# A change to a kernel

A Trainium2 kernel in Tile for eight cores. Each change is traced through the code before it is run; then its result is given, and at the end why.

## The inputs

From the reference program:

~~~python
D_MODEL = 1024
BATCH = 1
SEQ = 1024
DEPTH = 1
CHUNK = 64
N_MEM = 256
HEAD_DIM = 64
D_MIX = D_MODEL
FOX_HEADS = D_MIX // 2 // HEAD_DIM
CHK_HEADS = D_MIX // 2 // HEAD_DIM
D_FOX = FOX_HEADS * HEAD_DIM
D_CHK = CHK_HEADS * HEAD_DIM
LEFT_CHUNKS = 8
BAND = (LEFT_CHUNKS + 1) * CHUNK
MAX_REL = 128
N_REL = 2 * MAX_REL + 1
Q_BLOCK = 128
MEM_HEADS = 4
MEM_HEAD_DIM = D_MODEL // MEM_HEADS
D_FF = 4 * D_MODEL
EPS = 1e-6
D_IN = 3 * D_FOX + FOX_HEADS + 3 * D_CHK
kernel_name = 'hybrid_fox_chunkrel_memxattn_block'
_drawn_inputs = setup_float32
def setup_float32(seed: int = 0) -> dict:
    key = jax.random.key(0)
    ks = jax.random.split(key, 24)
    f32 = jnp.float32
    def w(k, shape, fan_in):
        return jax.random.normal(k, shape, f32) * fan_in ** -0.5
    def gain(k, n):
        return 1.0 + 0.05 * jax.random.normal(k, (DEPTH, n), f32)
    return {
        'x': jax.random.normal(ks[0], (BATCH, SEQ, D_MODEL), f32),
        'mem': jax.random.normal(ks[1], (BATCH, N_MEM, D_MODEL), f32),
        'w_in': w(ks[2], (DEPTH, D_MODEL, D_IN), D_MODEL),
        'b_fgt': 3.0 + 0.1 * jax.random.normal(ks[3], (DEPTH, FOX_HEADS), f32),
        'rel_bias': 0.2 * jax.random.normal(ks[4], (DEPTH, CHK_HEADS, N_REL), f32),
        'g_fox_out': gain(ks[5], D_FOX),
        'g_chk_out': gain(ks[6], D_CHK),
        'w_out': w(ks[7], (DEPTH, D_MIX, D_MODEL), D_MIX),
        'g_mix_pre': gain(ks[8], D_MODEL),
        'g_mix_post': gain(ks[9], D_MODEL),
        'g_mem_kv': gain(ks[10], D_MODEL),
        'w_mq': w(ks[11], (DEPTH, D_MODEL, D_MODEL), D_MODEL),
        'w_mk': w(ks[12], (DEPTH, D_MODEL, D_MODEL), D_MODEL),
        'w_mv': w(ks[13], (DEPTH, D_MODEL, D_MODEL), D_MODEL),
        'w_mo': w(ks[14], (DEPTH, D_MODEL, D_MODEL), D_MODEL),
        'g_mem_pre': gain(ks[15], D_MODEL),
        'g_mem_post': gain(ks[16], D_MODEL),
        'w_ff1': w(ks[17], (DEPTH, D_MODEL, D_FF), D_MODEL),
        'w_ff2': w(ks[18], (DEPTH, D_FF, D_MODEL), D_FF),
        'g_ff_pre': gain(ks[19], D_MODEL),
        'g_ff_post': gain(ks[20], D_MODEL),
    }
def setup_float32(seed=0):
    import zlib
    import numpy as np
    out = dict(_drawn_inputs(seed))
    spreads = {}
    factors = {}
    for name, (base, spread) in spreads.items():
        noise = np.random.default_rng([zlib.crc32(name.encode()), seed]).standard_normal(out[name].shape)
        drawn = base * np.exp(spread * noise) if base else spread * noise
        out[name] = __import__('jax').numpy.asarray(drawn.astype(out[name].dtype))
    for name, factor in factors.items():
        out[name] = (out[name] * factor).astype(out[name].dtype)
    return out
def setup_inputs():
    return {k: jnp.asarray(v).astype(jnp.bfloat16) for k, v in setup_float32(0).items()}
~~~

## The kernel

This version passes the check below. Lines that stand in the diff are not repeated here, as marked.

~~~python
import contextlib
import concourse.bass as bass
from concourse import mybir
from concourse.replica_groups import PhysicalAddress, get_dma_mask_from_physical, logical_to_physical_core_id
BF = mybir.dt.bfloat16
F32 = mybir.dt.float32
ACT = mybir.ActivationFunctionType
ALU = mybir.AluOpType
AX = mybir.AxisListType
EPS = 1e-6
NEG = -1e30
GROUPS = [list(range(8))]
def input_shard_spec():
    ab = ("core_a", "core_b")
    full = ("core_a", "core_b", "hbm")
    return {
        "mem": (None, "hbm", None),
        "w_mq": (None, None, ab),
        "w_mk": (None, None, ab),
        "w_mv": (None, None, ab),
        "w_mo": (None, ab, None),
        "rel_bias": (None, full, None),
        "b_fgt": (None, full),
    }
def kernel(tc, ins, outs):
    nc = tc.nc
    V, S, PE, G, SP = nc.vector, nc.scalar, nc.tensor, nc.gpsimd, nc.sync
    x = ins["x"][0]
    w_in = ins["w_in"][0].rearrange("(t p) c -> p t c", p=128)
    out = outs[0][0]
    S.preload_act_table_set("natural_log_exp_and_others")
    stack = contextlib.ExitStack()
    ET = mybir.EngineType
    with stack:
        stack.enter_context(tc.manual_schedule())
# ... lines 36 to 42 stand in the diff
            return big.tile(shape, dt, name=name, offset=off)
# ... lines 44 to 52 stand in the diff
        xs = [at(O_AB + 16 * K + 2 * K * i, [128, 1024], BF, "xt%d" % i) for i in range(8)]
        xT = at(O_AB, [128, 8, 1024], BF, "xT")
        for i in range(8):
            SP.dma_start(out=xs[i][:], in_=x[i * 128:(i + 1) * 128, :])
        gr = c([40, 128], BF, "gr")
        S.dma_start(out=gr[0:8, :], in_=ins["g_mix_pre"][0].rearrange("(t p) -> t p", p=128))
        trow = c([1, 257], BF, "trow")
        S.dma_start(out=trow[:], in_=ins["rel_bias"][0])
        pid = SP.partition_id()
        W = at(O_E, [128, 8, 386], BF, "W")
        for g in (0, 1, 2):
            SP.dma_start(out=W[:, :, g * 128:g * 128 + 64], in_=w_in[:, :, bass.ds(pid * 64 + g * 512, 64)])
            SP.dma_start(out=W[:, :, g * 128 + 64:g * 128 + 128], in_=w_in[:, :, bass.ds(pid * 64 + 1544 + g * 512, 64)])
            if g == 2:
                SP.dma_start(out=W[:, :, 384:385], in_=w_in[:, :, bass.ds(pid + 1536, 1)], allow_slow_non_contiguous=True)
        brow = c([128, 1], BF, "brow")
        SP.dma_start(out=brow[:], in_=ins["b_fgt"][0].partition_broadcast(128))
        epsc = c([128, 1], F32, "epsc")
        V.memset(epsc[:], EPS)
        ident = c([128, 128], BF, "ident")
        J = c([128, 128], BF, "J")
        Mf = c([128, 128], BF, "Mf")
        H4 = c([128, 128], BF, "H4")
        tri = c([128, 128], F32, "tri")
        ones = c([128, 128], F32, "ones")
        onec = c([128, 1], BF, "onec")
        o8 = c([128, 8], F32, "o8")
        ex = c([128, 9], F32, "ex")
        text = c([1, 400], BF, "text")
        gc = c([128, 8], F32, "gc")
        gc2 = c([128, 24], F32, "gc2")
        t256 = c([1, 1], F32, "t256")
        Hk = c([128, 256], BF, "Hk")
        ssq = c([128, 8], F32, "ssq")
        rs = c([128, 8], F32, "rs")
        dg = [c([128, 128], BF, "dg%d" % i) for i in range(6)]
        tdr = nc.dram_tensor("tdr", [1, 400], BF)
        o = O_T
        fqT = at(o, [128, 1024], BF, "fqT"); o += 2 * K
# ... lines 92 to 105 stand in the diff
        G.affine_select(out=ident[:], in_=ident[:], pattern=[[-1, 128]], compare_op=ALU.not_equal, fill=1.0, base=0, channel_multiplier=1)
        V.memset(text[:], 0.0)
        G.memset(J[:], 0.0)
        G.affine_select(out=J[:], in_=J[:], pattern=[[1, 128]], compare_op=ALU.not_equal, fill=1.0, base=-127, channel_multiplier=1)
        G.memset(Mf[:], 0.0)
        G.affine_select(out=Mf[:], in_=Mf[:], pattern=[[1, 128]], compare_op=ALU.is_ge, fill=NEG, base=-127, channel_multiplier=1)
        G.memset(H4[:], 0.0)
# ... lines 113 to 119 stand in the diff
            S.activation(out=o_, in_=o_, func=ACT.Exp, scale=-0.5)
        def sumsq(i):
            if i % 2 == 0 or i == 7:
                S.activation(out=junka[:], in_=xs[i][:], func=ACT.Square, scale=1.0 / 32, accum_out=ssq[:, i:i + 1])
            else:
                V.scalar_tensor_tensor(out=junkv[:], in0=xs[i][:], scalar=1.0 / 1024, in1=xs[i][:],
                                       op0=ALU.mult, op1=ALU.mult, accum_out=ssq[:, i:i + 1])
        def rsx(i):
            rsq(rs[:, i:i + 2], ssq[:, i:i + 2], epsc[:])
        def xpose(i):
            V.tensor_scalar(out=dg[i % 6][:], in0=ident[:], scalar1=rs[:, i:i + 1], scalar2=None, op0=ALU.mult)
            for h in range(2):
                tp = pl_()
                for d in range(4):
                    PE.matmul(tp[:, d * 128:(d + 1) * 128], lhsT=xs[i][:, (h * 4 + d) * 128:(h * 4 + d + 1) * 128], rhs=dg[i % 6][:], start=True, stop=True)
                tps[i, h] = tp
        tps = {}
        def xevac(i):
            for h in range(2):
                (S.copy if h else V.tensor_copy)(out=xT[:, h * 4:h * 4 + 4, i * 128:(i + 1) * 128], in_=tps[i, h][:].rearrange("p (t s) -> p t s", t=4))
        gps = plt()
        PE.transpose(gps[:, 0:8], gr[0:8, :], ident[0:8, 0:8])
        sumsq(0); sumsq(1)
        V.tensor_copy(t256[:], trow[0:1, 256:257])
        V.tensor_scalar(out=text[0:1, 0:257], in0=trow[:], scalar1=t256[:], scalar2=None, op0=ALU.subtract)
        V.tensor_copy(gc[:], gps[:, 0:8])
        G.dma_start(out=tdr[:, :], in_=text[:])
        rsx(0)
        sumsq(2); sumsq(3)
        xpose(0); xpose(1)
        rsx(2)
        xpose(2); xpose(3)
        sumsq(4); sumsq(5)
        xevac(0); xevac(1)
        sumsq(7)
        rsx(4)
        sumsq(6)
        xevac(2); xevac(3)
        xpose(4); xpose(5)
        rsx(6)
        xevac(4)
        xpose(6); xpose(7)
        xevac(5); xevac(6); xevac(7)
        G.dma_start(out=Hk[:], in_=bass.AP(tdr, 1, [[1, 128], [1, 256]]))
        gb = gc[:].unsqueeze(2)
        for g in range(3):
            w_ = 129 if g == 2 else 128
            G.tensor_tensor(out=W[:, :, g * 128:g * 128 + w_], in0=W[:, :, g * 128:g * 128 + w_], in1=gb.to_broadcast([128, 8, w_]), op=ALU.mult)
# ... lines 168 to 188 stand in the diff
        wmv = at(o, [128, 8, 256], BF, "wmv"); o += 4 * K
        wmq = at(o, [128, 8, 256], BF, "wmq"); o += 4 * K
        wmo = at(o, [128, 2, 1024], BF, "wmo"); o += 4 * K
        mT = at(o, [128, 8, 128], BF, "mT"); o += 2 * K
        kT = at(o, [128, 2, 128], BF, "kT"); o += 512
        vT = at(o, [128, 2, 128], BF, "vT"); o += 512
        wqT = at(o, [128, 2, 1024], BF, "wqT"); o += 4 * K
        assert o <= O_E + 32 * K
        ab = at(O_E + 32 * K, [128, 2048], BF, "ab")
        SP.dma_start(out=memt[:], in_=ins["mem"][0])
        for t_, nm in ((wmk, "w_mk"), (wmq, "w_mq"), (wmv, "w_mv"), (wmo, "w_mo")):
# ... lines 200 to 209 stand in the diff
        for nm in ("g_mix_post", "g_mem_post", "g_ff_pre", "g_ff_post"):
            t_ = c([128, 1024], BF, "b" + nm)
            SP.dma_start(out=t_[:], in_=ins[nm][0].partition_broadcast(128))
            grow[nm] = t_
        ffl = []
        ffo = [O_W1 + 8 * K * k for k in range(8)] + [O_E + 8 * K * k for k in range(4)] + [O_WO, O_WO + 8 * K, O_AB, O_AB + 8 * K]
        def ffload(k, after=None):
            t_ = at(ffo[k], [128, 4096], BF, "ff%d" % k)
            if k < 8:
                d = SP.dma_start(out=t_[:].rearrange("p (t n) -> p t n", t=8),
                                 in_=ins["w_ff1"][0].rearrange("(t p) n -> p t n", p=128)[:, :, k * 512:(k + 1) * 512])
            else:
                kk = k - 8
                d = SP.dma_start(out=t_[:].rearrange("p (a n) -> p a n", a=4),
                                 in_=ins["w_ff2"][0][kk * 512:(kk + 1) * 512, :].rearrange("(a p) n -> p a n", p=128))
            if len(ffl) >= 2:
                dep(d, ffl[-2][1], "pace")
            if after is not None:
                dep(d, after, "hold")
            ffl.append((t_, d))
        fl = c([128, 8], F32, "fl")
        def vproj(j0):
            ps = pl_()
            for k in range(2):
                j = j0 + k
                for t in range(8):
                    PE.matmul(ps[:, k * 256:k * 256 + 129], lhsT=xT[:, t, j * 128:(j + 1) * 128], rhs=W[:, t, 256:385],
# ... lines 237 to 243 stand in the diff
            for t in range(8):
                PE.matmul(ps[:], lhsT=W[:, t, g * 128:(g + 1) * 128], rhs=xT[:, t, cols], start=(t == 0), stop=(t == 7))
            if g == 0:
                V.tensor_scalar(out=cqT[0:64, cols], in0=ps[64:128, :], scalar1=0.125, scalar2=None, op0=ALU.mult)
                V.tensor_scalar(out=fqT[0:64, cols], in0=ps[0:64, :], scalar1=0.125, scalar2=None, op0=ALU.mult)
            else:
                S.copy(out=ckT[0:64, cols], in_=ps[64:128, :])
                S.copy(out=fkT[0:64, cols], in_=ps[0:64, :])
        bcol = c([128, 1], F32, "bcol")
        fb = c([128, 8], F32, "fb")
        fe = c([128, 8], F32, "fe")
        lf = c([128, 8], F32, "lf")
        nc8 = c([128, 8], F32, "nc8")
        def gate1():
            V.tensor_copy(bcol[:], brow[:])
            V.tensor_scalar(out=fb[:], in0=fl[:], scalar1=bcol[:], scalar2=None, op0=ALU.add)
            V.scalar_tensor_tensor(out=fe[:], in0=fb[:], scalar=-1.0, in1=fb[:], op0=ALU.mult, op1=ALU.max)
            S.activation(out=fe[:], in_=fe[:], func=ACT.Exp, scale=-1.0)
            S.activation(out=fe[:], in_=fe[:], func=ACT.Ln, bias=1.0)
        def gate2():
            V.scalar_tensor_tensor(out=lf[:], in0=fb[:], scalar=0.0, in1=fe[:], op0=ALU.min, op1=ALU.subtract)
            V.tensor_tensor_scan(out=ex[:, 1:9], data0=o8[:], data1=lf[:], initial=0.0, op0=ALU.mult, op1=ALU.add)
        def gate3():
            cps = pl_()
            PE.matmul(cps[:, 0:8], lhsT=tri[:], rhs=lf[:], start=True, stop=False)
            PE.matmul(cps[:, 0:8], lhsT=ones[:], rhs=ex[:, 0:8], start=False, stop=True)
            V.tensor_scalar(out=nc8[:], in0=cps[:, 0:8], scalar1=-1.0, scalar2=None, op0=ALU.mult)
            V.tensor_copy(zk[:, :, 64], nc8[:])
            V.tensor_tensor(out=nc8[:], in0=nc8[:], in1=zk[:, :, 64], op=ALU.subtract)
            V.tensor_copy(zk[:, :, 65], nc8[:])
            V.tensor_tensor(out=zk[:, :, 66], in0=nc8[:], in1=zk[:, :, 65], op=ALU.subtract)
        def gate4():
            for h in range(2):
                ps = pl_()
# ... lines 278 to 369 stand in the diff
            rsq(mss[:], mss[:], epsc[:])
            V.tensor_scalar(out=dg[0][:], in0=ident[:], scalar1=mss[:], scalar2=None, op0=ALU.mult)
        def mem1():
            gps = plt()
            PE.transpose(gps[:, 0:24], gr2[0:24, :], ident[0:24, 0:24])
            V.tensor_copy(gc2[:], gps[:, 0:24])
            for h in range(2):
                tp = pl_()
                for d in range(4):
                    dd_ = h * 4 + d
                    PE.matmul(tp[:, d * 128:(d + 1) * 128], lhsT=memt[:, dd_ * 128:(dd_ + 1) * 128], rhs=dg[0][:], start=True, stop=True)
                V.tensor_tensor(out=mT[:, h * 4:h * 4 + 4, :], in0=tp[:].rearrange("p (t s) -> p t s", t=4),
                                in1=gc2[:, h * 4:h * 4 + 4].unsqueeze(2).to_broadcast([128, 4, 128]), op=ALU.mult)
        def memkv(wt, dst):
            ps = pl_()
            for e in range(2):
                for t in range(8):
                    PE.matmul(ps[:, e * 128:(e + 1) * 128], lhsT=wt[:, t, e * 128:(e + 1) * 128], rhs=mT[:, t, :], start=(t == 0), stop=(t == 7))
            S.copy(out=dst[:].rearrange("p a b -> p (a b)"), in_=ps[:, 0:256])
        def memq(e):
            tp = plt()
            for d in range(8):
                PE.transpose(tp[:, d * 128:(d + 1) * 128], wmq[:, d, e * 128:(e + 1) * 128], ident[:])
            (S.copy if e else V.tensor_copy)(out=wqT[:, e, :], in_=tp[:])
        def memA(h):
            ps = pl_()
            for d in range(4):
                for e in range(2):
                    dd_ = h * 4 + d
                    PE.matmul(ps[:, d * 128:(d + 1) * 128], lhsT=wqT[:, e, dd_ * 128:(dd_ + 1) * 128], rhs=kT[:, e, :], start=(e == 0), stop=(e == 1))
            V.scalar_tensor_tensor(out=ab[:, h * 512:(h + 1) * 512].rearrange("p (t m) -> p t m", t=4), in0=ps[:].rearrange("p (t m) -> p t m", t=4), scalar=1.0 / 16,
                                   in1=gc2[:, 8 + h * 4:12 + h * 4].unsqueeze(2).to_broadcast([128, 4, 128]), op0=ALU.mult, op1=ALU.mult)
        def memB(hf):
            ps = pl_()
# ... lines 404 to 434 stand in the diff
                PE.matmul(ps[:, 0:w], lhsT=ident[:], rhs=src, start=True, stop=True)
# ... lines 436 to 545 stand in the diff
        def norm0(st, eps, name):
            ste = c([128, 1], F32, name + "e")
            V.tensor_tensor(out=ste[:], in0=st[:, 0:1], in1=eps, op=ALU.add)
            return ste
        def norm1(st, ste, name):
            rr = c([128, 1], F32, name)
            S.activation(out=rr[:], in_=st[:, 1:2], func=ACT.Ln, bias=ste[:])
            S.activation(out=rr[:], in_=rr[:], func=ACT.Exp, scale=-0.5)
            return rr
        def xpre(resb):
            tp = [pl_(), pl_()]
            for d in range(8):
                PE.matmul(tp[d // 4][:, (d % 4) * 128:(d % 4 + 1) * 128], lhsT=resb[:, d * 128:(d + 1) * 128], rhs=ident[:], start=(d % 4 == 0), stop=False)
            return tp
        def xposed(tp, tgt, rr, dst):
            S.activation(out=dd[:], in_=ident[:], func=ACT.Copy, scale=rr[:])
            for d in range(8):
                PE.matmul(tp[d // 4][:, (d % 4) * 128:(d % 4 + 1) * 128], lhsT=tgt[:, d * 128:(d + 1) * 128], rhs=dd[:], start=False, stop=(d % 4 == 3))
            V.tensor_copy(dst[:, 0:4, :], tp[0][:].rearrange("p (t s) -> p t s", t=4))
            S.copy(out=dst[:, 4:8, :], in_=tp[1][:].rearrange("p (t s) -> p t s", t=4))
        st1 = c([128, 2], F32, "st1")
        for hf in range(2):
            V.scalar_tensor_tensor(out=tt[:, H[hf]], in0=pf[hf][:], scalar=rf[:], in1=pc[:, H[hf]], op0=ALU.mult, op1=ALU.add)
            S.activation(out=junka[:, H[hf]], in_=tt[:, H[hf]], func=ACT.Square, scale=1.0 / 32, accum_out=st1[:, hf:hf + 1])
        tp1 = xpre(xo)
        warm(3, wo[:, 0, 0:512])
        ste = norm0(st1, epsc[:], "rr1")
        for hf in range(2):
            V.tensor_tensor(out=tg[:, H[hf]], in0=tt[:, H[hf]], in1=grow["g_mix_post"][:, H[hf]], op=ALU.mult)
        rr1 = norm1(st1, ste, "rr1")
        xposed(tp1, tg, rr1, x1T)
        m1 = c([128, 2], F32, "m1")
        for hf in range(2):
            V.scalar_tensor_tensor(out=x1[:, H[hf]], in0=tg[:, H[hf]], scalar=rr1[:], in1=xo[:, H[hf]], op0=ALU.mult, op1=ALU.add)
            S.activation(out=junka[:, H[hf]], in_=x1[:, H[hf]], func=ACT.Square, scale=1.0 / 32, accum_out=m1[:, hf:hf + 1])
# ... lines 581 to 587 stand in the diff
            pl = pl_()
            for d in range(8):
# ... lines 590 to 616 stand in the diff
        for k in range(12, 16):
            ffload(k)
        x2 = at(O_AB + 16 * K, [128, 1024], F32, "x2")
        x2T = at(O_AB + 20 * K, [128, 8, 128], BF, "x2T")
        aT = at(O_AB + 22 * K, [128, 32, 128], BF, "aT")
        tg3 = at(O_AB + 30 * K, [128, 1024], BF, "tg3")
        st2 = c([128, 2], F32, "st2")
        for hf in range(2):
            S.activation(out=junka[:, H[hf]], in_=pmo[hf][:], func=ACT.Square, scale=1.0 / 32, accum_out=st2[:, hf:hf + 1])
            V.tensor_tensor(out=tg2[:, H[hf]], in0=pmo[hf][:], in1=g2f[:, H[hf]], op=ALU.mult)
            if hf == 0:
                ste = norm0(st2, epsc[:], "rr2")
        warm(3, x1b[:, 0:512])
        rr2 = norm1(st2, ste, "rr2")
        xposed(tp2, tg2, rr2, x2T)
        for hf in range(2):
            V.scalar_tensor_tensor(out=x2[:, H[hf]], in0=pmo[hf][:], scalar=rr2[:], in1=grow["g_mem_post"][:, H[hf]], op0=ALU.mult, op1=ALU.mult)
        G.tensor_tensor(out=x2[:], in0=x2[:], in1=x1[:], op=ALU.add)
        m2 = c([128, 1], F32, "m2")
        S.activation(out=junka[:], in_=x2[:], func=ACT.Square, scale=1.0 / 32, accum_out=m2[:])
        e2 = c([128, 1], F32, "e2")
        V.tensor_scalar(out=e2[:], in0=m2[:], scalar1=EPS, scalar2=None, op0=ALU.add)
        V.tensor_tensor(out=e2[:], in0=e2[:], in1=e2[:], op=ALU.mult)
        V.tensor_scalar(out=e2[:], in0=e2[:], scalar1=EPS, scalar2=None, op0=ALU.mult)
        rls = [at(o_rl + 2 * K * k, [128, 512], F32, "rl%d" % k) for k in range(2)]
        for b in range(8):
            ps = pl_()
            for k in range(4):
                for d in range(8):
                    PE.matmul(ps[:, k * 128:(k + 1) * 128], lhsT=ffl[b][0][:, d * 512 + k * 128:d * 512 + (k + 1) * 128], rhs=x2T[:, d, :], start=(d == 0), stop=(d == 7))
            rl = rls[b % 2]
            S.activation(out=rl[:], in_=ps[:], func=ACT.Relu)
            V.tensor_tensor(out=aT[:, b * 4:(b + 1) * 4, :].rearrange("p a c -> p (a c)"), in0=rl[:], in1=ps[:], op=ALU.mult)
        py = [pl_(), pl_()]
        st3 = c([128, 2], F32, "st3")
        oall = at(O_W1, [128, 8, 1024], BF, "oall")
        G.memset(oall[:], 0.0)
        with tc.collective(replica_groups=GROUPS, shared_outs=[oall[:]], sems=2) as cc:
            order = [(f, hf) for f in range(24) for hf in range(2)] + [(f, hf) for hf in range(2) for f in range(24, 32)]
            for f, hf in order:
                PE.matmul(py[hf][:], lhsT=aT[:, f, :], rhs=ffl[8 + f // 4][0][:, (f % 4) * 1024 + hf * 512:(f % 4) * 1024 + (hf + 1) * 512],
                          start=(f == 0), stop=(f == 31))
            for hf in range(2):
                S.activation(out=junka[:, H[hf]], in_=py[hf][:], func=ACT.Square, scale=1.0 / 32, accum_out=st3[:, hf:hf + 1])
                V.tensor_tensor(out=tg3[:, H[hf]], in0=py[hf][:], in1=grow["g_ff_post"][:, H[hf]], op=ALU.mult)
                if hf == 0:
                    ste = norm0(st3, e2[:], "rr3")
            rr3 = norm1(st3, ste, "rr3")
            for hf in range(2):
                V.scalar_tensor_tensor(out=ob[:, H[hf]], in0=tg3[:, H[hf]], scalar=rr3[:], in1=x2[:, H[hf]], op0=ALU.mult, op1=ALU.add)
            for arm in tc.SwitchCoreId([ET.Pool], n=256):
                rank = arm.logical % 8
                if rank == 0:
                    cc.wait_entry_barrier(synchronizes=[oall[:]])
                    for hf in range(2):
                        cc.wait_inc(cc.sems[hf], 80, acquire=[oall[:, :, H[hf]]])
                else:
                    root = logical_to_physical_core_id(arm.logical - rank, arm.node_id_4)
                    pa_ = PhysicalAddress.from_phys(root, node_id=arm.node_id_4)
                    for hf in range(2):
                        cc.remote_dma(oall[:, rank, H[hf]], ob[:, H[hf]], remote_sem=cc.sems[hf], pid=pa_.pnc, routing_id=pa_.rid,
                                      dma_engine_mask=get_dma_mask_from_physical(arm.pa.phys, root))
        rows = out.rearrange("(r p) n -> p r n", p=128)
        SP.dma_start(out=rows[:, 0, :], in_=ob[:])
        for hf in range(2):
            SP.dma_start(out=rows[:, 1:8, H[hf]], in_=oall[:, 1:8, H[hf]])
~~~

## The check

Each version is built for the chip and then run in the instruction-level simulator with its race detector on. The run must end, and the outputs must be finite and agree with the reference within bounds. A version can fail by a data race, a semaphore race, a deadlock, NaN or inf, wrong values, a read of memory that it has not written, or a refusal by the build. The simulator fills memory that was never written with NaN and refuses most reads of bytes that still belong to an earlier tile. Tile gives a tile its slot at its first write; tiles of one tag take their slots in the order in which the code first writes them, while other ready work may be reordered; a deadlock over slots is found when the kernel is built. The race detector takes semaphore waits and drains, with what follows from them, as order. Queue order serves between TensorE's matmuls and transposes, except in the row-tile case below; on another engine it does not order a compute instruction's write after an earlier compute instruction's read, whatever the distance. It also counts as data races, when nothing orders them, two engines on one PSUM bank and 32-partition quadrant, reads included; two matmuls from different row tiles of one tiling mode into one bank and quadrant; and two Pool instructions in which different Q7 cores both read or both write the same 16 partitions, the cores being counted from each operand's start partition. A wait on an engine's compute instruction covers its earlier compute instructions. Most reads of SBUF or PSUM bytes last written under another tensor's name are refused, padding included.

## Change 1, to the kernel above

~~~diff
--- before.py
+++ after.py
@@ -36,7 +36,15 @@
         pool = lambda name, bufs=1, **kw: stack.enter_context(tc.tile_pool(name=name, bufs=bufs, **kw))
         cst = pool("cst")
         big = pool("big")
-        psl = pool("psl", bufs=8, space=bass.MemoryType.PSUM)
+        PS = {}
+        pstack = contextlib.ExitStack()
+        stack.push(pstack)
+        def psum(**kinds):
+            pstack.close()
+            PS.clear()
+            for nm, (bufs, key) in kinds.items():
+                PS[key] = (nm, pstack.enter_context(tc.tile_pool(name=nm, bufs=bufs, space=bass.MemoryType.PSUM, reuse_waits="tile")))
+        psum(pse=(8, 1))
         K = 1024
         O_AB, O_E, O_WO, O_W1, O_T = 0, 32 * K, 68 * K, 84 * K, 148 * K
         def at(off, shape, dt, name):
@@ -44,9 +52,11 @@
         def c(shape, dt, name):
             return cst.tile(shape, dt, name=name)
         def pl_():
-            return psl.tile([128, 512], F32, name="pl")
+            return PS[1][1].tile([128, 512], F32, name="pl")
         def plt():
-            return psl.tile([128, 1024], BF, name="plt", tag="pl")
+            return PS[1][1].tile([128, 1024], BF, name="plt", tag="pl")
+        def pl2():
+            return PS[2][1].tile([128, 1024], F32, name="pl2")
         def dep(a, b, why):
             tc.add_manual_dep(a.ins, b.ins.name,
                               mybir.DependencyInfo(mybir.DependencyClass.Sync, mybir.DependencyReason.DATA), reason=why)
@@ -92,14 +102,13 @@
         fkT = at(o, [128, 1024], BF, "fkT"); o += 2 * K
         cqT = at(o, [128, 1024], BF, "cqT"); o += 2 * K
         ckT = at(o, [128, 1024], BF, "ckT"); o += 2 * K
-        va = at(o, [128, 8, 4, 64], BF, "va"); o += 4 * K
+        va = at(o, [128, 8, 2, 64], BF, "va"); o += 2 * K
         zk = at(o, [128, 8, 67], BF, "zk"); o += 1152
-        junkv = at(o, [128, 1024], BF, "junkv")
-        o_ys = o; o += 2 * K
-        rcs = [at(o + 2 * K * k, [128, 512], F32, "rc%d" % k) for k in range(2)]; o += 4 * K
-        pts = [at(o + K * k, [128, 512], BF, "pt%d" % k) for k in range(6)]; o += 6 * K
-        yf = at(o, [128, 12, 128], BF, "yf"); o += 3 * K
-        yc = at(o, [128, 12, 128], BF, "yc"); o += 3 * K
+        o_p = o = O_T + 12 * K; o += 12 * K
+        junkv = at(o_p, [128, 1024], BF, "junkv")
+        ysr = at(o, [128, 2, 8, 64], BF, "ysr"); o += 2 * K
+        yr = at(o, [128, 2, 8, 64], BF, "yr"); o += 2 * K
+        yT = at(o, [128, 2, 4, 128], BF, "yT"); o += 2 * K
         pc = at(o, [128, 1024], F32, "pc"); o += 4 * K
         junka = at(o, [128, 1024], BF, "junka"); o += 2 * K
         G.memset(ident[:], 0.0)
@@ -113,7 +122,7 @@
         G.memset(H4[64:128, 64:128], NEG)
         G.memset(tri[:], 1.0)
         G.affine_select(out=tri[:], in_=tri[:], pattern=[[1, 128]], compare_op=ALU.is_ge, fill=0.0, base=0, channel_multiplier=-1)
-        G.memset(ckT[64:65, :], -1.0)
+        G.memset(ckT[64:65, :], 0.0)
         G.memset(cqT[64:65, :], 0.0)
         def rsq(o_, i_, eps, scale=1.0):
             S.activation(out=o_, in_=i_, func=ACT.Ln, bias=eps, scale=scale)
@@ -168,21 +177,17 @@
         G.memset(Hk[0:64, 0:64], NEG)
         G.memset(o8[:], 1.0)
         G.memset(ex[:], 0.0)
-        G.memset(va[:, :, 1::2, :], 1.0)
         G.memset(ones[:], 1.0)
         G.memset(zk[:], 0.0)
         G.memset(fkT[64:96, :], 0.0)
         G.memset(fqT[64:96, :], 1.0)
-        G.memset(fqT[96:97, :], 0.0)
-        G.memset(fkT[96:97, :], -1.0)
         G.memset(onec[:], 1.0)
         g2f = c([128, 1024], BF, "g2f")
         gr2 = c([40, 128], BF, "gr2")
         for k, nm in enumerate(["g_mem_kv", "g_mem_pre"]):
             SP.dma_start(out=gr2[k * 8:(k + 1) * 8, :], in_=ins[nm][0].rearrange("(t p) -> t p", p=128))
         for m, nm in enumerate(["g_fox_out", "g_chk_out"]):
-            SP.dma_start(out=gr2[16 + 4 * m:20 + 4 * m, :].rearrange("s (a p) -> s a p", a=2),
-                         in_=ins[nm][0].rearrange("(a s p) -> s a p", a=2, s=4))
+            SP.dma_start(out=gr2[16 + 4 * m:20 + 4 * m, :], in_=ins[nm][0].rearrange("(t p) -> t p", p=128))
         o = O_E + 6400
         memt = at(o, [128, 1024], BF, "memt"); o += 2 * K
         wmk = at(o, [128, 8, 256], BF, "wmk"); o += 4 * K
@@ -200,10 +205,7 @@
             SP.dma_start(out=t_[:], in_=ins[nm][0].rearrange("(t p) c -> p t c", p=128))
         wo = at(O_WO, [128, 8, 1024], BF, "wo")
         wsrc = ins["w_out"][0]
-        for m in range(2):
-            for a in range(2):
-                SP.dma_start(out=wo[a * 64:(a + 1) * 64, m * 4:(m + 1) * 4, :],
-                                           in_=wsrc[m * 512 + a * 256:m * 512 + (a + 1) * 256, :].rearrange("(s p) n -> p s n", p=64))
+        SP.dma_start(out=wo[:], in_=wsrc.rearrange("(s p) n -> p s n", p=128))
         xo = c([128, 1024], BF, "xo")
         SP.dma_start(out=xo[:], in_=x[bass.ds(pid * 128, 128), :])
         grow = {}
@@ -237,7 +239,7 @@
                               start=(t == 0), stop=(t == 7))
             pv = ps[:].rearrange("p (k c) -> p k c", k=2)
             S.copy(out=fl[:, j0:j0 + 2], in_=pv[:, :, 128])
-            S.copy(out=va[:, j0:j0 + 2, 0::2, :], in_=pv[:, :, 0:128].rearrange("p k (a c) -> p k a c", a=2))
+            S.copy(out=va[:, j0:j0 + 2, :, :], in_=pv[:, :, 0:128].rearrange("p k (a c) -> p k a c", a=2))
         def qkproj(g, h):
             cols = slice(h * 512, (h + 1) * 512)
             ps = pl_()
@@ -278,92 +280,70 @@
                 for k in range(4):
                     PE.matmul(ps[0:67, k * 128:(k + 1) * 128], lhsT=zk[:, 4 * h + k, :], rhs=ident[:], start=True, stop=True)
                 S.copy(out=fkT[64:67, h * 512:(h + 1) * 512], in_=ps[64:67, :])
-        mxf = c([128, 8], BF, "mxf")
-        mxc = c([128, 8], BF, "mxc")
-        mx2 = c([128, 16, 2], BF, "mx2")
-        def rowmax(mx, t, base, n, qt, kt, kk, extra):
-            cuts = [(0, n)] if n <= 512 else [(0, n - 512), (n - 512, n)]
-            for i, (c0, c1) in enumerate(cuts):
-                ps = pl_()
+        psum(pss=(2, 2), pso=(4, 1))
+        ptp = [at(o_p + 2 * K * k, [128, 1024], BF, "pq%d" % k) for k in range(3)]
+        ptt = [at(o_p + 6 * K + 2 * K * k, [128, 1024], BF, "pt%d" % k) for k in range(3)]
+        nmx = {k: c([128, 8], F32, "nmx" + k) for k in "fc"}
+        den = {k: c([128, 8], F32, "den" + k) for k in "fc"}
+        cnt = {"p": 0, "t": 0}
+        live = {}
+        accs = {}
+        def lo_of(kind, t):
+            return max(0, t - 4) if kind == "c" else 0
+        def smx(kind, t):
+            lo = lo_of(kind, t)
+            n = (t + 1 - lo) * 128
+            if kind == "c":
+                qt, kt, kk = cqT, ckT, 65
+                extra = [(n - 128, Hk[:, 0:128])]
+                if t >= 1:
+                    extra.append((n - 256, Hk[:, 128:256]))
+                if t >= 4:
+                    extra.append((0, H4[:]))
+            else:
+                qt, kt, kk = fqT, fkT, 67
+                extra = [(n - 128, Mf[:])]
+            ps = pl2()
+            for c0 in range(0, n, 512):
+                c1 = min(n, c0 + 512)
                 ex_ = [e for e in extra if c0 <= e[0] < c1]
-                PE.matmul(ps[:, 0:c1 - c0], lhsT=qt[0:kk, t * 128:(t + 1) * 128], rhs=kt[0:kk, base + c0:base + c1], start=True, stop=not ex_)
+                PE.matmul(ps[:, c0:c1], lhsT=qt[0:kk, t * 128:(t + 1) * 128], rhs=kt[0:kk, lo * 128 + c0:lo * 128 + c1], start=True, stop=not ex_)
                 for q, e in enumerate(ex_):
-                    PE.matmul(ps[:, e[0] - c0:e[0] - c0 + 128], lhsT=e[1], rhs=J[:], start=False, stop=(q == len(ex_) - 1))
-                dst = mx[:, t:t + 1] if len(cuts) == 1 else mx2[:, t + (8 if mx is mxc else 0), i:i + 1]
-                V.reduce_max(out=dst, in_=ps[:, 0:c1 - c0], axis=AX.X)
-            if t == 7:
-                a = 12 if mx is mxc else 4
-                V.reduce_max(out=mx[:, 4:8], in_=mx2[:, a:a + 4, :], axis=AX.X)
-        def fmax(t):
-            n = (t + 1) * 128
-            rowmax(mxf, t, 0, n, fqT, fkT, 97, [(n - 128, Mf[:])])
-        def cmax(t):
-            lo = max(0, t - 4)
-            n = (t + 1 - lo) * 128
-            extra = [(n - 128, Hk[:, 0:128])]
-            if t >= 1:
-                extra.append((n - 256, Hk[:, 128:256]))
-            if t >= 4:
-                extra.append((0, H4[:]))
-            rowmax(mxc, t, lo * 128, n, cqT, ckT, 65, extra)
-        def mrow(mx, dst, row, g):
-            ps = pl_()
-            for k in range(4):
-                t = 4 * g + k
-                PE.matmul(ps[:, k * 128:(k + 1) * 128], lhsT=mx[:, t:t + 1].to_broadcast([128, 128]), rhs=ident[:], start=True, stop=True)
-            S.copy(out=dst[row:row + 1, g * 512:(g + 1) * 512], in_=ps[row:row + 1, :])
-        DIAG = [[(0, 0, 512, 0)], [(1, 128, 512, 0), (3, 384, 512, 384)], [(2, 256, 512, 0)]]
-        FSL = {0: DIAG, 1: [[(j, 0, 512, 0)] for j in range(4)] + [[(j + 4, a, b, p) for (j, a, b, p) in s_] for s_ in DIAG]}
-        CSL = {0: DIAG, 1: [[(3, 0, 512, 0)], [(4, 0, 512, 0)], [(2, 0, 384, 0), (0, 0, 128, 384)],
-                            [(5, 128, 512, 0), (7, 384, 512, 384)], [(1, 0, 256, 0), (6, 256, 512, 256)]]}
-        npt = [0]
-        accs = {}
-        queue = []
-        def slot(kind, g, n):
-            sl = (CSL if kind == "c" else FSL)[g]
-            q0 = g * 512
-            ps = pl_()
-            tot = 0
-            for (j, a, b, p) in sl[n]:
-                adds = []
-                for t in range(4 * g + a // 128, 4 * g + b // 128):
-                    m = None
-                    if kind == "f":
-                        if t == j:
-                            m = Mf[:]
-                    elif t == j:
-                        m = Hk[:, 0:128]
-                    elif t == j + 1:
-                        m = Hk[:, 128:256]
-                    elif t == j + 4:
-                        m = H4[:]
-                    if m is not None:
-                        adds.append((t * 128 - q0 - a + p, m))
-                kt, qt, kk = (ckT, cqT, 65) if kind == "c" else (fkT, fqT, 97)
-                PE.matmul(ps[:, p:p + b - a], lhsT=kt[0:kk, j * 128:(j + 1) * 128], rhs=qt[0:kk, q0 + a:q0 + b], start=True, stop=not adds)
-                for i, (o_, m) in enumerate(adds):
-                    PE.matmul(ps[:, o_:o_ + 128], lhsT=J[:], rhs=m, start=False, stop=(i == len(adds) - 1))
-                tot = max(tot, p + b - a)
-            pt = pts[npt[0] % 6]
-            npt[0] += 1
-            S.activation(out=pt[:, 0:tot], in_=ps[:, 0:tot], func=ACT.Exp)
-            queue.append((kind, g, n, pt))
-        def pv():
-            kind, g, n, pt = queue.pop(0)
-            sl = (CSL if kind == "c" else FSL)[g]
-            if n == 0:
+                    PE.matmul(ps[:, e[0]:e[0] + 128], lhsT=e[1], rhs=J[:], start=False, stop=(q == len(ex_) - 1))
+            V.reduce_max(out=nmx[kind][:, t:t + 1], in_=ps[:, 0:n], axis=AX.X, negate=True)
+            p = ptp[cnt["p"] % 3]
+            cnt["p"] += 1
+            S.activation(out=p[:, 0:n], in_=ps[:, 0:n], func=ACT.Exp, bias=nmx[kind][:, t:t + 1], accum_out=den[kind][:, t:t + 1])
+            live[kind, t] = p
+        def ptr(kind, t, eng=None):
+            nb = t + 1 - lo_of(kind, t)
+            p = live[kind, t]
+            pt = ptt[cnt["t"] % 3]
+            cnt["t"] += 1
+            cuts = [(0, nb)] if nb <= 5 else [(0, nb // 2), (nb // 2, nb)]
+            for i, (b0, b1) in enumerate(cuts):
+                tp = plt()
+                for b in range(b0, b1):
+                    PE.transpose(tp[:, (b - b0) * 128:(b - b0 + 1) * 128], p[:, b * 128:(b + 1) * 128], ident[:])
+                e = (S.copy if i else V.tensor_copy) if len(cuts) == 2 else (S.copy if eng == "s" else V.tensor_copy)
+                e(out=pt[:, b0 * 128:b1 * 128], in_=tp[:, 0:(b1 - b0) * 128])
+            live[kind, t] = pt
+        def ppv(kind, t, last=False):
+            lo = lo_of(kind, t)
+            nb = t + 1 - lo
+            g = t // 4
+            if (kind, g) not in accs:
                 accs[kind, g] = pl_()
             acc = accs[kind, g]
-            v0 = 2 if kind == "c" else 0
-            for i, (j, a, b, p) in enumerate(sl[n]):
-                PE.matmul(acc[:, a:b], lhsT=va[:, j, v0:v0 + 2, :].rearrange("p a c -> p (a c)"), rhs=pt[:, p:p + b - a],
-                          start=(n == 0 and i == 0), stop=(n == len(sl) - 1 and i == len(sl[n]) - 1))
-            if n == len(sl) - 1:
-                rc = rcs[g]
-                p0 = 64 if kind == "c" else 0
-                S.activation(out=rc[0:64, :], in_=acc[64:128, :], func=ACT.Ln)
-                S.activation(out=rc[0:64, :], in_=rc[0:64, :], func=ACT.Exp, scale=-1.0)
-                return V.tensor_tensor(out=ys[p0:p0 + 64, g * 512:(g + 1) * 512], in0=acc[0:64, :], in1=rc[0:64, :], op=ALU.mult)
+            a = 1 if kind == "c" else 0
+            pt = live[kind, t]
+            for b in range(nb):
+                PE.matmul(acc[:, (t % 4) * 64:(t % 4 + 1) * 64], lhsT=pt[:, b * 128:(b + 1) * 128], rhs=va[:, lo + b, a, :], start=(b == 0), stop=(b == nb - 1))
+            if last:
+                s_ = slice(4 * g, 4 * g + 4)
+                V.reciprocal(out=den[kind][:, s_], in_=den[kind][:, s_])
+                V.tensor_tensor(out=ysr[:, a, s_, :], in0=acc[:, 0:256].rearrange("p (t d) -> p t d", t=4),
+                                in1=den[kind][:, s_].unsqueeze(2).to_broadcast([128, 4, 64]), op=ALU.mult)
         def mem0():
             mss = c([128, 1], F32, "mss")
             S.activation(out=junka[:], in_=memt[:], func=ACT.Square, scale=1.0 / 32, accum_out=mss[:])
@@ -404,31 +384,28 @@
             for e in range(2):
                 PE.matmul(ps[:], lhsT=vT[:, e, :], rhs=wmo[:, e, hf * 512:(hf + 1) * 512], start=(e == 0), stop=(e == 1))
             S.copy(out=ab[:, 1024 + hf * 512:1024 + (hf + 1) * 512], in_=ps[:])
-        ys = at(o_ys, [128, 1024], BF, "ys")
         AB = at(O_AB, [128, 8, 2048], BF, "AB")
-        def wofold(r):
-            G.tensor_tensor(out=wo[:, r, :], in0=wo[:, r, :], in1=gc2[:, 16 + r:17 + r].to_broadcast([128, 1024]), op=ALU.mult)
-        def a2a(p0, dst, sem):
-            n = 0
-            for b in range(2):
-                n += cc.remote_dma_broadcast_einops(dst[b * 64:(b + 1) * 64, 4 - 4 * b:12 - 4 * b, :], ys[p0:p0 + 64, :], remote_sem=sem, rearrange="R p (S f) -> S p R f")
-            return n
-        sqf = c([128, 4, 128], BF, "sqf")
-        sqc = c([128, 4, 128], BF, "sqc")
         H = [slice(0, 512), slice(512, 1024)]
-        def sidesq(y, sq, m):
-            S.activation(out=sq[:], in_=y[:, 4:8, :], func=ACT.Square)
-            p2 = pl_()
+        def side_t(a):
+            tp = plt()
             for s_ in range(4):
-                PE.matmul(p2[:, 0:1], lhsT=sq[:, s_, :], rhs=onec[:], start=(s_ == 0), stop=(s_ == 3))
-            rr = c([128, 1], F32, "rmix%d" % m)
-            rsq(rr[:], p2[:, 0:1], epsc[:], scale=1.0 / 512)
+                PE.transpose(tp[:, s_ * 128:(s_ + 1) * 128], yr[:, a, 2 * s_:2 * s_ + 2, :].rearrange("p r d -> p (r d)"), ident[:])
+            for k in range(2):
+                V.tensor_tensor(out=yT[:, a, 2 * k:2 * k + 2, :], in0=tp[:, k * 256:(k + 1) * 256].rearrange("p (s q) -> p s q", s=2),
+                                in1=gc2[:, 16 + 4 * a + 2 * k:18 + 4 * a + 2 * k].unsqueeze(2).to_broadcast([128, 2, 128]), op=ALU.mult)
+        def side_r(a):
+            sm = c([128, 1], F32, "sm%d" % a)
+            S.activation(out=junka[:, 0:512], in_=yr[:, a, :, :].rearrange("p r d -> p (r d)"), func=ACT.Square, accum_out=sm[:])
+            rr = c([128, 1], F32, "rmix%d" % a)
+            rsq(rr[:], sm[:], epsc[:], scale=1.0 / 512)
             return rr
-        def side(y, m, hf):
-            po = pl_()
-            for s_ in range(4):
-                last = PE.matmul(po[:], lhsT=y[:, 4 + s_, :], rhs=wo[:, m * 4 + s_, H[hf]], start=(s_ == 0), stop=(s_ == 3))
-            return po, last
+        def side_m(a):
+            po = [pl_(), pl_()]
+            for k in range(2):
+                for hf in range(2):
+                    for s_ in (2 * k, 2 * k + 1):
+                        first = PE.matmul(po[hf][:], lhsT=yT[:, a, s_, :], rhs=wo[:, a * 4 + s_, H[hf]], start=(s_ == 0), stop=(s_ == 3))
+            return po, first
         def warm(n, src, w=512):
             ps = pl_()
             for _ in range(n):
@@ -436,110 +413,96 @@
         qkproj(0, 0)
         qkproj(1, 0)
         qkproj(0, 1)
-        cmax(0); cmax(1)
+        smx("c", 3)
         qkproj(1, 1)
-        cmax(2); cmax(3)
+        smx("c", 2)
         mem0()
         vproj(0)
         vproj(2)
-        mrow(mxc, cqT, 64, 0)
+        ptr("c", 3)
+        smx("c", 1)
         vproj(4)
-        slot("c", 0, 0)
-        cmax(4)
         vproj(6)
-        slot("c", 0, 1)
+        ptr("c", 2, "s")
+        smx("c", 0)
+        ppv("c", 3)
+        gate1()
         mem1()
-        gate1()
-        cmax(5)
-        slot("c", 0, 2)
-        pv()
+        smx("c", 4)
+        ptr("c", 1)
+        ppv("c", 2)
+        gate2()
         memkv(wmk, kT)
-        pv()
-        gate2()
-        cmax(6)
+        smx("c", 5)
+        ptr("c", 0, "s")
+        ppv("c", 1)
+        gate3()
         memq(0)
-        pv()
-        gate3()
-        cmax(7)
+        smx("c", 6)
+        ptr("c", 4)
+        ppv("c", 0, last=True)
         memq(1)
         memkv(wmv, vT)
-        mrow(mxc, cqT, 64, 1)
+        gate4()
+        smx("c", 7)
+        ptr("c", 5, "s")
+        ppv("c", 4)
         memA(0); memA(1)
-        gate4()
         memB(0); memB(1)
         coll = contextlib.ExitStack()
-        cc = coll.enter_context(tc.collective(replica_groups=GROUPS, shared_outs=[AB[:], yf[:], yc[:]], sems=3))
+        cc = coll.enter_context(tc.collective(replica_groups=GROUPS, shared_outs=[AB[:], yr[:]], sems=3))
         nAB = cc.remote_dma_broadcast_einops(AB[:], ab[:], remote_sem=cc.sems[0], repeat="R p f -> S p R f")
-        slot("c", 1, 0)
-        fmax(0); fmax(1)
-        slot("c", 1, 1)
-        pv()
-        fmax(2)
-        slot("c", 1, 2)
-        pv()
-        fmax(3)
-        slot("c", 1, 3)
-        pv()
-        fmax(4)
-        mrow(mxf, fqT, 96, 0)
-        slot("c", 1, 4)
+        def a2a(a, sem):
+            return cc.remote_dma_broadcast_einops(yr[:, a, :, :], ysr[:, a, :, :].rearrange("p t d -> p (t d)"), remote_sem=sem, rearrange="R p (S f) -> S p R f")
+        smx("f", 7)
+        ptr("c", 6)
+        ppv("c", 5)
+        smx("f", 6)
+        ptr("c", 7, "s")
+        ppv("c", 6)
+        smx("f", 5)
+        ptr("f", 7)
+        ppv("c", 7, last=True)
+        nC = a2a(1, cc.sems[1])
         ffload(0)
-        pv()
-        fmax(5)
-        pv()
-        for r in (4, 5, 6, 7):
-            wofold(r)
-        nC = a2a(64, yc, cc.sems[1])
-        for r in range(4):
-            wofold(r)
         G.tensor_tensor(out=g2f[:], in0=grow["g_mem_post"][:], in1=grow["g_ff_pre"][:], op=ALU.mult)
-        slot("f", 0, 0)
-        fmax(6)
-        slot("f", 0, 1)
-        pv()
-        fmax(7)
-        slot("f", 0, 2)
-        pv()
-        mrow(mxf, fqT, 96, 1)
-        pv()
+        for t in (4, 3, 2, 1, 0):
+            smx("f", t)
+            ptr("f", t + 2)
+            ppv("f", t + 3, last=(t == 1))
         cc.wait_inc(cc.sems[0], nAB, acquire=[AB[:]])
-        cc.wait_inc(cc.sems[1], nC, acquire=[yc[:]])
-        slot("f", 1, 0)
-        slot("f", 1, 1)
-        slot("f", 1, 2)
-        for n in range(3, 7):
-            pv()
-            slot("f", 1, n)
-        pv()
-        rc_ = sidesq(yc, sqc, 1)
-        pcs = [side(yc, 1, hf)[0] for hf in range(2)]
-        pv()
+        cc.wait_inc(cc.sems[1], nC, acquire=[yr[:, 1, :, :]])
+        ptr("f", 1)
+        ppv("f", 2)
+        ptr("f", 0)
+        ppv("f", 1)
+        ppv("f", 0, last=True)
+        nF = a2a(0, cc.sems[2])
+        cc.wait_inc(cc.sems[2], nF, acquire=[yr[:, 0, :, :]])
+        side_t(1)
+        rc_ = side_r(1)
+        pcs, _ = side_m(1)
         V.tensor_scalar(out=pc[:, H[0]], in0=pcs[0][:], scalar1=rc_[:], scalar2=None, op0=ALU.mult)
-        fin = pv()
         S.activation(out=pc[:, H[1]], in_=pcs[1][:], func=ACT.Copy, scale=rc_[:])
-        nF = a2a(0, yf, cc.sems[2])
-        cc.wait_inc(cc.sems[2], nF, acquire=[yf[:]])
         coll.close()
+        psum(psl=(8, 1))
         o = O_T
         x1 = at(o, [128, 1024], F32, "x1"); o += 4 * K
         tt = at(o, [128, 1024], F32, "tt"); o += 4 * K
         tg = at(o, [128, 1024], BF, "tg"); o += 2 * K
         x1b = at(o, [128, 1024], BF, "x1b"); o += 2 * K
-        o = O_T + 12 * K + 1152 + 2 * K
+        o = o_p
         o_rl = o
         pm = at(o, [128, 1024], BF, "pm"); o += 2 * K
         pmT = at(o, [128, 8, 128], BF, "pmT"); o += 2 * K
         tg2 = at(o, [128, 1024], BF, "tg2"); o += 2 * K
         x1T = at(o, [128, 8, 128], BF, "x1T"); o += 2 * K
         ob = at(o, [128, 1024], BF, "ob"); o += 2 * K
-        warm(5, wo[:, 0, 0:512])
-        rf = sidesq(yf, sqf, 0)
-        pf = []
-        for hf in range(2):
-            p_, fop = side(yf, 0, hf)
-            pf.append(p_)
-            if hf == 0:
-                fops = [fop]
+        warm(3, wo[:, 0, 0:512])
+        side_t(0)
+        rf = side_r(0)
+        pf, fop = side_m(0)
+        fops = [fop]
         for k in range(1, 12):
             ffload(k, after=fops[0] if k == 1 else None)
         dd = c([128, 128], BF, "dd")
@@ -581,7 +544,7 @@
         r1 = norm1(m1, norm0(m1, epsc[:], "r1"), "r1")
         G.tensor_tensor(out=x1b[:], in0=x1[:], in1=grow["g_ff_pre"][:], op=ALU.mult)
         mx = c([128, 4], F32, "mx")
-        den = c([128, 4], F32, "den")
+        mden = c([128, 4], F32, "mden")
         dh = [c([128, 128], BF, "dh%d" % h) for h in range(4)]
         pmo = []
         def mlog(h):
@@ -590,27 +553,35 @@
                 PE.matmul(pl[:, 0:256], lhsT=x1T[:, d, :], rhs=AB[:, h * 2:(h + 1) * 2, d * 128:(d + 1) * 128], start=(d == 0), stop=(d == 7))
             V.reduce_max(out=mx[:, h:h + 1], in_=pl[:, 0:256], axis=AX.X)
             V.tensor_scalar(out=mx[:, h:h + 1], in0=mx[:, h:h + 1], scalar1=r1[:], scalar2=-1.0, op0=ALU.mult, op1=ALU.mult)
-            S.activation(out=pm[:, h * 256:(h + 1) * 256], in_=pl[:, 0:256], func=ACT.Exp, scale=r1[:], bias=mx[:, h:h + 1], accum_out=den[:, h:h + 1])
+            S.activation(out=pm[:, h * 256:(h + 1) * 256], in_=pl[:, 0:256], func=ACT.Exp, scale=r1[:], bias=mx[:, h:h + 1], accum_out=mden[:, h:h + 1])
         def mlog2(h):
-            V.reciprocal(out=den[:, h:h + 1], in_=den[:, h:h + 1])
-            V.tensor_scalar(out=dh[h][:], in0=ident[:], scalar1=den[:, h:h + 1], scalar2=None, op0=ALU.mult)
-        def mpv(h):
+            V.reciprocal(out=mden[:, h:h + 1], in_=mden[:, h:h + 1])
+            V.tensor_scalar(out=dh[h][:], in0=ident[:], scalar1=mden[:, h:h + 1], scalar2=None, op0=ALU.mult)
+        def mtr(h):
             tp = pl_()
             for r in range(2):
                 PE.matmul(tp[:, r * 128:(r + 1) * 128], lhsT=pm[:, (2 * h + r) * 128:(2 * h + r + 1) * 128], rhs=dh[h][:], start=True, stop=True)
             S.copy(out=pmT[:, 2 * h:2 * h + 2, :], in_=tp[:, 0:256].rearrange("p (t s) -> p t s", t=2))
+        def mpv(h):
             if not pmo:
                 pmo.extend([pl_(), pl_()])
             for hf in range(2):
                 for r in (2 * h, 2 * h + 1):
                     PE.matmul(pmo[hf][:], lhsT=pmT[:, r, :], rhs=AB[:, r, 1024 + hf * 512:1024 + (hf + 1) * 512], start=(r == 0), stop=(r == 7))
-        for h in range(4):
-            mlog(h)
-            if h:
-                mlog2(h - 1)
+        mlog(0)
+        mlog(1)
+        mlog2(0)
+        mlog(2)
+        mlog2(1)
+        mlog(3)
+        mtr(0)
+        mlog2(2)
+        mtr(1)
         mpv(0)
         mlog2(3)
+        mtr(2)
         mpv(1)
+        mtr(3)
         mpv(2)
         tp2 = xpre(x1b)
         mpv(3)
~~~

### Trace

1. Hunks in order.
   - `psl` (8 banks) becomes `psum(...)`, which closes the old PSUM pool and opens new ones: `pse` (8 x 1 bank), `pss` (2) plus `pso` (4), `psl` (8). `pl2` is [128,1024] F32.
   - SBUF map: `va` loses its ones columns; `ys`, `rcs`, `yf`, `yc` go; `ysr`, `yr`, `yT` come; `junkv` moves to `o_p`.
   - Memsets: `ckT` row 64 becomes 0, and the row-96 lines go.
   - Loads: `gr2` rows 16 to 23 and `wo` take plain channel order. `vproj` writes the narrower `va`.
   - Attention: `smx`, `ptr`, `ppv` replace `rowmax`, `mrow`, `slot`, `pv`.
   - `wofold` goes; `side_t`, `side_r`, `side_m` and a one-call `a2a` come.
   - The schedule, `den` renamed `mden`, and `mtr` split from `mpv`.

2. PSUM space. `pl2` is 4096 bytes per partition, 2 banks; 2 x 2 + 4 x 1 = 8, the Trainium skill's bank count. Does a tile outlive its pool? `gps` and every `tps` are evacuated by `xevac(7)` before `pss` opens. `pcs` is read by the two writes of `pc` before `coll.close()` and `psum(psl=...)`. The collective opens and closes inside the `pss`/`pso` span. `pl_` looks up `PS[1]` at call time, so `qkproj` and `gate3` use `pso`. Nothing crosses.

3. SBUF map. 4 x 2 KiB, `va` 8x2x64x2 = 2 KiB, `zk` 1152: 11.125 KiB, under `o_p` = O_T+12K. `ptp` fills 12 to 18K, `ptt` 18 to 24K, `ysr` 24 to 26, `yr` 26 to 28, `yT` 28 to 30, `pc` to 34, `junka` to 36K; the old end was 37.125K. `cst` loses two 1 KiB tiles and gains a few columns, so total space falls. The later `pm`..`ob` cover 12 to 22K, over `pq`/`pt` only; `x1`..`x1b` cover 0 to 12K. `ysr`, still a DMA source late, is under none of them.

4. Score pieces in `smx`. For t=7 fox: lo=0, n=1024, pieces 0:512 and 512:1024, one bank each; `Mf` at 896 goes to the second. For c, t=4: n=640; `H4` at 0 and Hk's second half at 384 fall in bank one, Hk's first at 512 in bank two. For c, t=0: n=128, one extra. Each bank has one start matmul covering its whole range, then adds. The operand order `lhsT=e[1], rhs=J` is that of the old query-row `rowmax`, so mask orientation holds.

5. Removed max rows. Fox used kk=97 with row 96; now kk=67 covers rows 0 to 66. `fqT[64:96]` is 1.0 and `fkT[64:67]` comes from `gate4`, which stands before `smx("f", 7)`. Chunk row 64 is 0 times 0. The max now enters as `bias=nmx` after `negate=True`, in F32, giving exp(s - max); the per-query cumulative gate cancels in the softmax. The diagonal keeps every maximum finite. No NaN arises.

6. Could VectorE's `reduce_max` and ScalarE's Exp read one bank together? The Exp takes `nmx[kind][:, t:t + 1]`, which the reduce writes, so Tile orders them. Both may read PSUM by the Trainium skill's page on PSUM, and `accum_out` is F32 in SBUF.

7. Rotation of `ptp` (3 buffers). Order c3→0, c2→1, c1→2, c0→0. `ptr("c",3)` precedes c0's `smx`. c4→1 follows `ptr("c",2)`; c5→2 follows `ptr("c",1)`. In the middle, f7→2 follows `ptr("c",5)` and f5→1 follows `ptr("c",7)`. At the end, f1→2 follows `ptr("f",4)` and f0→0 follows `ptr("f",3)`. `ptt` lags by one: c3→0, c2→1, c1→2, c0→0 after `ppv("c",3)`; finally f1→2 and f0→0, the latter after `ppv("f",3)`. No live block is overwritten.

8. `ptr` sizes: nb=5 gives 640 bf16 columns, 1280 bytes; nb=8 splits 4 and 4. The transpose output is bf16, as the Trainium skill requires. Columns read from `p` are exactly the n written.

9. Accumulators. In `ppv`, t%4 picks 64 columns of one bank. Each `start` clears the bank's bits, not the data, as the Trainium skill says of `first_mm`. Is another group open then? Each t runs b=0 to nb-1 to its end before the next t, so finished sums survive. Last calls: c0 after 3,2,1; c7 after 4,5,6; f4 (loop t=1) after 7,6,5; f0 after 3,2,1. All four quarters and `den` columns exist when read.

10. Slots of `pso`. Could a long-lived acc starve the four? With acc live, `ptr("f",7)` adds two and `mem1` at most three; `side_m` holds two with `side_t`'s one after the accs are gone. The peak stays within four, each released by an instruction earlier in code order. If slots rotated strictly, acc c0 would block; but the passing code kept its c1 accumulator across more than eight later allocations, so any free slot is taken. In `pss`, each tile frees after its own Exp.

11. Exchange. Source [128,512] with S=8, f=64: block S holds queries of core S; destination `yr[:, a, R, :]` holds head R. Flattened (r d) is the channel r*64+d. `side_t` takes heads 2s, 2s+1: channel s*128+p, matching `wo` in `(s p)` and `gc2[:,16+4a+s]` from `(t p)`. The gain multiplies after the squares are taken in `side_r`, as the norm wants, and replaces `wofold`.

12. Semaphores: three, one per transfer: sems[0] nAB, sems[1] nC, sems[2] nF. Could waiting on sems[1] before `a2a(0)` lock the cores? Each sends `a2a(1)` before that wait, and it depends on no later receipt. `yr` halves are disjoint, each acquired by its own wait before `side_t` reads it, and `yr` bytes carry no earlier tenant.

13. Projection order: `smx("c",3)` needs q and k columns below 512, ready after `qkproj(1,0)`; `smx("c",4)` follows `qkproj(1,1)`. `ppv("c",3)` needs `va` 0 to 3, from `vproj(0)`, `vproj(2)`. `gate1` follows `vproj(6)`. `va[:, lo+b, a]` takes a=0 fox, a=1 chunk, as W's columns lie.

14. Tail. `side_m(0)` opens two groups in two banks, start at s_=0, stop at 3. `wo` is overwritten only by `ffload(12)`, after the last `warm`. `mlog2(h)` precedes `mtr(h)` for all h, and `mtr(h)` precedes `mpv(h)`; `pmo` starts at r=0, ends at r=7. `fin` has no remaining reader.

15. Weighing. No step reached a fault. The riskiest new access is the split `yr`, written remotely in two parts; `cc.wait_inc(cc.sems[2], nF, acquire=[yr[:, 0, :, :]])` and its sems[1] fellow close it. What remains open is builder acceptance of `reuse_waits="tile"` and `negate=True`, which the printed lines cannot settle. The forecast is a pass.

Verdict before the run: it passes the check (chance of passing: 82 in 100).

### Result

The version passed the check.

## Why change 1 passed

A near version deadlocked:

~~~text
concourse.bass_interp.DeadlockException: Deadlock detected!
Tile pm_966 (needed by I-1085, InstActivation from kernel.py::556) is waiting for a slot of tag 'offset=162944 bytes=2048 bufs=1 align_bytes=32' of pool 'big' (bufs=1); live tiles on the bytes of that tag's free slots: x1b_965.
Tile ff14_1178 (needed by I-1179, InstDMACopy from kernel.py::225) is waiting for a slot of tag 'offset=0 bytes=8192 bufs=1 align_bytes=32' of pool 'big' (bufs=1); live tiles on the bytes of that tag's free slots: AB_388.
If tiles on the same bytes must be live at the same time, give one of them other bytes, for example with offset= or a larger ring window.
[cut]
~~~

From that version to this one:

~~~diff
--- before.py
+++ after.py
@@ -105,6 +105,6 @@
         va = at(o, [128, 8, 2, 64], BF, "va"); o += 2 * K
         zk = at(o, [128, 8, 67], BF, "zk"); o += 1152
-        junkv = at(o, [128, 1024], BF, "junkv")
-        o_p = o; o += 12 * K
+        o_p = o = O_T + 12 * K; o += 12 * K
+        junkv = at(o_p, [128, 1024], BF, "junkv")
         ysr = at(o, [128, 2, 8, 64], BF, "ysr"); o += 2 * K
         yr = at(o, [128, 2, 8, 64], BF, "yr"); o += 2 * K
~~~

The tightest place is the SBUF map under `o_p`, from which the memory-attention tiles are cut. The four projections, `va` and `zk` fill 8 KiB + 2 KiB + 1152 bytes, so `o` stands at O_T + 11392. `x1b` is laid at O_T + 10 KiB and ends at O_T + 12 KiB.

In the near version `o_p = o`, that is 151552 + 11392 = 162944, the offset in the message. `pm` is the first of the tail's tiles cut from `o_p`, and so shared the last 896 bytes of `x1b`. `mlog` writes `pm` while `x1b` still has readers: `xpre(x1b)` comes after `mlog(3)`, and `warm(3, x1b[:, 0:512])` later still. Tile holds `pm` until `x1b` is released, and those readers are TensorE matmuls that stand in its queue behind `mtr`, which reads `pm`. The message names exactly `pm_966` waiting on live `x1b_965`. `ff14` on `AB` is likely downstream, since `AB` is read by `mpv`, which needs `pm`.

Here `o_p = o = O_T + 12 * K` puts `pm` at 163840, where `x1b` ends. `pm` to `ob` then overlay only attention scratch and the dead `junkv`. The kernel before the change used `O_T + 12 * K + 1152 + 2 * K`, which also cleared `x1b`. The rule, that tiles live together need separate bytes, is stated in the message.

On a chip. No chip run of this version is shown, and a pass in the simulator leaves that open.

The trace in hindsight. Step 3 decided it: `x1`..`x1b` cover 0 to 12K and `pm`..`ob` start at 12K, so nothing live together shares bytes.

Step 3, "over `pq`/`pt` only": `junkv` at `o_p` also lies there, at 12 to 14K; it is dead by then.

Step 11, "after the squares are taken in `side_r`": `side_t` is called before `side_r`. The squares are safe because they read `yr`, while the gain goes only into `yT`.

Step 14, "overwritten only by `ffload(12)`": `wo` is 16 KiB, so `ffload(13)` at O_WO + 8 KiB overwrites it too. Nor do these loads come "after the last `warm`": `warm(3, x1b[:, 0:512])` follows them in the code, and only the last `warm` that reads `wo` precedes them.

Step 12 asked about a held wait; `cc.wait_inc` by default holds no engine.

Step 10 leaned on the allocator taking any free slot, and step 15 left `reuse_waits="tile"` and `negate=True` open. The pass settles these for the build and simulator.

To carry over. When scratch at hand-set offsets shrinks and a later phase reuses the region, compare in bytes the start of each reused base with the end of every tile still read in that phase, as with `pm` against `x1b`.
